# A change to a kernel

A Trainium2 kernel in raw Bass. Each change is traced through the code before it is run; then its result is given, and at the end why.

## The inputs

From the reference program:

~~~python
D_MODEL = 1024
BATCH = 1
SEQ = 512
DEPTH = 1
DEC_BATCH = 8
DEC_SEQ = 16
PAST_LEN = 512
CHUNK = 64
N_HEADS = 8
HEAD_DIM = 64
ATTN_WIDTH = N_HEADS * HEAD_DIM
CONV_WIDTH = 512
CONV_K = 3
Q_BLOCK = 128
N_GROUPS = 4
EXPERTS_PER_GROUP = 4
N_EXPERTS = N_GROUPS * EXPERTS_PER_GROUP
TOP_K = 2
D_EXPERT = 512
PLE_DIM = 256
EPS = 1e-6
IN_SIZES = (ATTN_WIDTH, ATTN_WIDTH, ATTN_WIDTH, CONV_WIDTH, CONV_WIDTH, CONV_WIDTH, D_MODEL, D_MODEL)
IN_TOTAL = sum(IN_SIZES)
kernel_name = "stickbreak_shortconv_hmoe_stream_step"
_drawn_inputs = setup_inputs
def setup_inputs(seed: int = 0) -> dict:
    key = jax.random.key(seed)
    ks = jax.random.split(key, 32)
    def nrm(k, shape, scale=1.0):
        return jax.random.normal(k, shape, jnp.float32) * scale
    L = DEPTH
    return {
        'x_prompt': nrm(ks[0], (BATCH, SEQ, D_MODEL)),
        'x_sample': nrm(ks[1], (DEC_BATCH, DEC_SEQ, D_MODEL)),
        'cache_k': nrm(ks[2], (L, DEC_BATCH, PAST_LEN, N_HEADS, HEAD_DIM)),
        'cache_v': nrm(ks[3], (L, DEC_BATCH, PAST_LEN, N_HEADS, HEAD_DIM)),
        'state_conv': nrm(ks[4], (L, DEC_BATCH, CONV_K - 1, CONV_WIDTH)),
        'p_prompt': nrm(ks[5], (L, BATCH, SEQ, PLE_DIM)),
        'p_sample': nrm(ks[6], (L, DEC_BATCH, DEC_SEQ, PLE_DIM)),
        'ln_mix': 1.0 + nrm(ks[7], (L, D_MODEL), 0.05),
        'w_in': nrm(ks[8], (L, D_MODEL, IN_TOTAL), D_MODEL ** -0.5),
        'q_norm': 1.0 + nrm(ks[9], (L, HEAD_DIM), 0.05),
        'k_norm': 1.0 + nrm(ks[10], (L, HEAD_DIM), 0.05),
        'conv_w': nrm(ks[11], (L, CONV_K, CONV_WIDTH), CONV_K ** -0.5),
        'w_attn_branch': nrm(ks[12], (L, ATTN_WIDTH, D_MODEL), ATTN_WIDTH ** -0.5),
        'w_conv_branch': nrm(ks[13], (L, CONV_WIDTH, D_MODEL), CONV_WIDTH ** -0.5),
        'w_out': nrm(ks[14], (L, D_MODEL, D_MODEL), D_MODEL ** -0.5),
        'ln_ffn': 1.0 + nrm(ks[15], (L, D_MODEL), 0.05),
        'w_router_group': nrm(ks[16], (L, D_MODEL, N_GROUPS), D_MODEL ** -0.5),
        'b_router_group': nrm(ks[17], (L, N_GROUPS), 0.01),
        'w_router_expert': nrm(ks[18], (L, D_MODEL, N_EXPERTS), D_MODEL ** -0.5),
        'b_router_expert': nrm(ks[19], (L, N_EXPERTS), 0.01),
        'w_exp_gate': nrm(ks[20], (L, N_EXPERTS, D_MODEL, D_EXPERT), D_MODEL ** -0.5),
        'w_exp_up': nrm(ks[21], (L, N_EXPERTS, D_MODEL, D_EXPERT), D_MODEL ** -0.5),
        'w_exp_down': nrm(ks[22], (L, N_EXPERTS, D_EXPERT, D_MODEL), D_EXPERT ** -0.5),
        'ln_ple': 1.0 + nrm(ks[23], (L, D_MODEL), 0.05),
        'w_ple_gate': nrm(ks[24], (L, D_MODEL, D_MODEL), D_MODEL ** -0.5),
        'w_ple_proj': nrm(ks[25], (L, PLE_DIM, D_MODEL), PLE_DIM ** -0.5),
    }
def setup_inputs(seed=0):
    import zlib
    import numpy as np
    out = dict(_drawn_inputs(seed))
    spreads = {}
    factors = {'q_norm': 4.24, 'b_router_group': 11.064, 'b_router_expert': 5.901, 'ln_ple': 7.294}
    for name, (base, spread) in spreads.items():
        noise = np.random.default_rng([zlib.crc32(name.encode()), seed]).standard_normal(out[name].shape)
        drawn = base * np.exp(spread * noise) if base else spread * noise
        out[name] = __import__('jax').numpy.asarray(drawn.astype(out[name].dtype))
    for name, factor in factors.items():
        out[name] = (out[name] * factor).astype(out[name].dtype)
    return out
~~~

## The kernel

This version passes the check below. Parts that the changes do not touch are left out, as marked.

~~~python
from contextlib import ExitStack
import numpy as np
import concourse.bass as bass
from concourse import mybir
F32, F32R, BF16, I32 = mybir.dt.float32, mybir.dt.float32r, mybir.dt.bfloat16, mybir.dt.int32
ACT, ALU, AX = mybir.ActivationFunctionType, mybir.AluOpType, mybir.AxisListType
P = 128
D = 1024
KD = D // P
TP, B, TS = 512, 8, 16
T = TP + B * TS
NT = T // P
W = 512
KW = W // P
H, HD = 8, 64
HP = H // 2
PAST = 512
KB = PAST // P
NG, EG = 4, 4
NE = NG * EG
FE = 512
PLE = 256
EPS = 1e-6
C = 128
OV_TILES = (T - C) // P
RING = 4
W_IN_COLS = [0, 1, 2, 4, 5, 3]
U_A, U_C, U_D, U_P, U_M, U_G = 0, 24, 48, 56, 58, 250
CH_A, CH_C, CH_D, CH_P, CH_G = 0, 6, 14, 16, 18
NSTREAM = 12
G_X, G_STATE, G_QK, G_CONV, G_PLE, G_R, G_F = 0, 10, 11, 21, 22, 27, 37
class Unit:
    def __init__(self, c, stride=0, k=0):
        self.c, self.stride, self.k, self.slot = c, stride, k, c % RING
    def plus(self, n):
        return Unit(self.c + n, self.stride, self.k)
    def count(self, less=0):
        return (self.c + 1 - less) + self.stride * self.k
    def turn16(self):
        return 16 * (self.c // RING + 1) + 16 * (self.stride // RING) * self.k
    def mm(self, less=0):
        return 5 * (self.c + 1 - less) + 5 * self.stride * self.k
def program(nc, I, O):
    ctx = ExitStack()
    with ctx:
        base = 16512
        cursor = [base]
        def at(name, shape, dt, off):
            return nc.alloc_sbuf_tensor_at(name, shape, dt, offset=off)
        def size(shape, dt=F32):
            n = 2 if dt == BF16 else 4
            for s in shape[1:]:
                n *= s
            return (n + 31) // 32 * 32
        def sb(name, shape, dt=F32):
            t = at(name, shape, dt, cursor[0])
            cursor[0] += size(shape, dt)
            return t
        class Region:
            def __init__(self, nbytes):
                self.start = cursor[0]
                self.end = self.start + nbytes
                cursor[0] += nbytes
            def lay(self, *specs):
                off, out = self.start, []
                for name, shape, dt in specs:
                    out.append(at(name, shape, dt, off))
                    off += size(shape, dt)
                assert off <= self.end, (specs, off, self.end)
                return out if len(out) > 1 else out[0]
# ... lines 71 to 73 left out
        before = sb("before", [P, P], BF16)
# ... lines 75 to 108 left out
        slotf = sb("slotf", [P, 4, 2, NT])
# ... lines 110 to 121 left out
        XR = Region(NT * D * 4)
        HT = Region(2 * KD * T * 4)
        CT = Region(2 * KW * T * 4)
        AT = Region(2 * KW * T * 4)
        QK = Region(2 * KW * T * 4)
        VV = Region(NT * W * 4)
        TAIL = Region(229344 - cursor[0])
# ... lines 129 to 138 left out
        up, us = TAIL.lay(("up", [P, KW, 2 + TP], F32), ("us", [P, KW, B, 2 + TS], F32))
# ... lines 140 to 162 left out
        NYG = 4
        yg = at("yg", [P, NYG, D], F32, VV.start)
        hn3, eo = QK.lay(("hn3", [P, 2, D], F32), ("eo", [P, 4, W], F32))
        bank = [ctx.enter_context(nc.psum_tensor(f"bank{i}", [P, 512], F32)) for i in range(8)]
        Xd = nc.dram_tensor("moe_rows", ((NE * C) + NE * OV_TILES * P, D), F32, kind="Internal").ap()
        Yd = nc.dram_tensor("moe_out", ((NE * C) + NE * OV_TILES * P, D), F32, kind="Internal").ap()
        def sem(name):
            return ctx.enter_context(nc.semaphore(name))
# ... lines 171 to 178 left out
        s_lo = sem("weights_lo")
# ... lines 180 to 254 left out
        s_o_pe = sem("overflow_products")
        s_o_act = sem("overflow_scalar")
        s_o_dve = sem("overflow_vector")
        s_o_st = sem("overflow_stored")
# ... lines 259 to 263 left out
        def load_unit(sp, u, src):
            if u.c >= RING:
                sp.wait_ge(s_lo, u.count(RING))
            sp.dma_start(raw[:, u.slot], src).then_inc(s_raw[u.slot], 16)
        def split_hi(act, u):
            act.wait_ge(s_raw[u.slot], u.turn16())
            if u.c >= RING:
                act.wait_ge(s_mm, u.mm(RING))
            nc.scalar.activation(whi[:, u.slot], raw[:, u.slot], ACT.Copy).then_inc(s_hi, 1)
        def split_lo(dve, u):
            dve.wait_ge(s_hi, u.count())
            nc.vector.tensor_tensor(out=wlo[:, u.slot], in0=raw[:, u.slot], in1=whi[:, u.slot].bitcast(F32),
                                    op=ALU.subtract).then_inc(s_lo, 1)
        def three(pe, out, a_hi, a_lo, b_hi, b_lo, first, last):
            pe.matmul(out, a_hi, b_hi, start=first, stop=False, skip_group_check=True)
            pe.matmul(out, a_lo, b_hi, start=False, stop=False, skip_group_check=True)
            return pe.matmul(out, a_hi, b_lo, start=False, stop=last, skip_group_check=True)
        def ring_bank(g):
            return bank[5 + g % 3]
        def rows(w, k0, col):
            return w[k0 * P:(k0 + 2) * P, col:col + W].rearrange("(k p) c -> p k c", p=P)
        def flat(name):
            return I[name].rearrange("o k n -> (o k) n")
        @block.sync
        def _(sp):
# ... lines 289 to 305 left out
            def cache(b, par, reuse):
                if reuse > 0:
                    sp.wait_ge(s_kt, 4 * b)
                sp.dma_start(kc[:, :, :], ck[:, bass.ds(b, 1)].rearrange("p o kb c -> p (o kb) c")).then_inc(s_kc, 16)
                if reuse > 1:
                    sp.wait_ge(s_avs, b - 1)
                sp.dma_start(vc[:, par], cv[:, bass.ds(b, 1)].rearrange("p o kb c -> p (o kb) c")).then_inc(s_vcl[par], 16)
                sp.dma_start(vn[:, par], vnew[bass.ds(b, 1)].rearrange("o s c -> s (o c)")).then_inc(s_vcl[par], 16)
# ... lines 314 to 350 left out
            dwn = I["w_exp_down"].rearrange("o e (k p) f -> p (o e) k f", p=P)
            def gate_up_src(e, j):
                return gup[j // 4][:, bass.ds(e, 1), 2 * (j % 4):2 * (j % 4) + 2].rearrange("p o k f -> p (o k) f")
            def down_src(e, j):
                return dwn[:, bass.ds(e, 1), 2 * (j % 2):2 * (j % 2) + 2,
                           (j // 2) * W:(j // 2 + 1) * W].rearrange("p o k f -> p (o k) f")
            for j in range(4):
                load_unit(sp, Unit(U_M + j), gate_up_src(0, j))
            sp.wait_ge(s_scat, 16 * 2 * NT)
            for e in range(2):
                sp.dma_start(xe[:, e], Xd[e * C:(e + 1) * C, :]).then_inc(s_xe[e], 16)
            for j in range(4, 8):
                load_unit(sp, Unit(U_M + j), gate_up_src(0, j))
            def expert_loads(e, par, rows_next=True):
                for j in range(4):
                    load_unit(sp, Unit(U_M - 4 + j, NSTREAM, e), gate_up_src(e, j))
                if rows_next:
                    sp.wait_ge(s_xt, 2 * e)
                    sp.dma_start(xe[:, 1 - par], Xd[bass.ds((e + 1) * C, C), :]).then_inc(s_xe[1 - par], 16)
                for j in range(4, 8):
                    load_unit(sp, Unit(U_M - 4 + j, NSTREAM, e), gate_up_src(e, j))
                for j in range(4):
                    load_unit(sp, Unit(U_M + 4 + j, NSTREAM, e), down_src(e - 1, j))
            with sp.Fori(0, NE // 2 - 1) as i:
                expert_loads(2 * i + 1, 1)
                expert_loads(2 * i + 2, 0)
            expert_loads(NE - 1, 1, rows_next=False)
            for j in range(4):
                load_unit(sp, Unit(U_G - 4 + j), down_src(NE - 1, j))
            sp.wait_ge(s_flag, 1)
            over = sp.value_load(flag[0:1, 0:1], min_val=0, max_val=1)
            with sp.If(over > 0):
                with sp.Fori(0, NE) as e:
                    with sp.Fori(0, OV_TILES) as o:
                        n = e * OV_TILES + o
                        sp.wait_ge(s_o_act, 3 * n + 3)
                        sp.dma_start(xe[:, 0], Xd[bass.ds(NE * C + n * P, P), :]).then_inc(s_o_x, 16)
                        for j in range(12):
                            if j >= RING:
                                sp.wait_ge(s_o_pe, 14 * n + j - 2)
                            sp.dma_start(raw[:, j % RING], gate_up_src(e, j) if j < 8 else down_src(e, j - 8)
                                         ).then_inc(s_o_raw[j % RING], 16)
            sp.dma_start(lnb[:, :], I["ln_ple"].to_broadcast([P, D])).then_inc(s_ln, 16)
            for i in range(8):
                load_unit(sp, Unit(U_G + i), rows(flat("w_ple_gate"), 2 * (i % 4), (i // 4) * W))
            for i in range(2 * NT):
                n, t = i // NT, i % NT
                dst = (O[0].rearrange("o (t p) d -> p (o t) d", p=P)[:, t] if t < NT - 1
                       else O[1].rearrange("b s d -> (b s) d"))
                sp.wait_ge(s_eo, i + 1)
                sp.dma_start(dst[:, n * W:(n + 1) * W], eo[:, i % 4]).then_inc(s_out[i % 4], 16)
            for i in range(4):
                sp.wait_ge(s_out[i], 16 * len(range(i, 2 * NT, 4)))
            sp.wait_ge(s_ko[0], 16 * 2)
            sp.wait_ge(s_ko[1], 16 * 3)
            sp.wait_ge(s_vout, 16 * NT)
            sp.wait_ge(s_ncvo, 32)
        @block.gpsimd
        def _(pool):
            pl_ = nc.gpsimd
            for tile, value in ((ident, 0.0), (um, -1.0), (neg, -1.0), (before, 1.0), (onesb, 1.0), (ones1, 1.0),
                                (mhalf, -0.5), (zero, 0.0)):
                pl_.memset(tile[:], value).then_inc(s_made, 1)
            pl_.memset(qbd[:], 0.0).then_inc(s_made, 1)
            pl_.iota(desc[:], pattern=[[-1, 4]], base=4, channel_multiplier=0,
                     allow_small_or_imprecise_dtypes=True).then_inc(s_made, 1)
            pl_.iota(eidx[:], pattern=[[1, NE]], base=0, channel_multiplier=0,
                     allow_small_or_imprecise_dtypes=True).then_inc(s_made, 1)
            pool.wait_ge(s_made, 11)
            pl_.affine_select(out=ident[:], in_=ident[:], compare_op=ALU.not_equal, fill=1.0, base=0,
                              pattern=[[-1, P]], channel_multiplier=1).then_inc(s_made, 1)
            pl_.affine_select(out=um[:], in_=um[:], compare_op=ALU.is_ge, fill=0.0, base=0,
                              pattern=[[-1, P]], channel_multiplier=1).then_inc(s_made, 1)
            pl_.affine_select(out=before[:], in_=before[:], compare_op=ALU.is_gt, fill=0.0, base=0,
                              pattern=[[1, P]], channel_multiplier=-1).then_inc(s_made, 1)
            with nc.allow_non_contiguous_dma(reason="small weights"):
                pool.dma_start(qkg[:, 0], I["q_norm"].to_broadcast([P, HD])).then_inc(s_const, 16)
                pool.dma_start(qkg[:, 1], I["k_norm"].to_broadcast([P, HD])).then_inc(s_const, 16)
            step = [0]
            def link(ins):
                step[0] += 1
                ins.then_inc(s_pc, 1)
                pool.wait_ge(s_pc, step[0])
            def row_rms(i):
                pool.wait_ge(s_sq, i + 1)
                link(pl_.tensor_scalar(rms[:, i:i + 1], ss[:, i:i + 1], 1.0 / D, EPS, ALU.mult, ALU.add))
                pl_.tensor_tensor(rr[:, i:i + 1], rms[:, i:i + 1], mhalf[:, 0:1], ALU.pow).then_inc(s_r, 1)
            for t in range(NT):
                row_rms(t)
            pool.wait_ge(s_const, 32)
            link(pl_.tensor_scalar(qkg[:, 0], qkg[:, 0], HD ** -0.5, 1.0, ALU.mult, ALU.mult))
            with nc.allow_non_contiguous_dma(reason="small weights"):
                for j in range(3):
# ... lines 444 to 455 left out
            def store_k(n):
                t = n - NT
                pool.wait_ge(s_qn2, n + 1)
                pool.dma_start(kp[:, t] if t < NT - 1 else ks, qn2[:, n % 2]).then_inc(s_ko[n % 2], 16)
            for n in range(2 * NT):
                pool.wait_ge(s_free, n + 1)
                if n:
                    pool.wait_ge(s_ssq, n)
                pl_.tensor_tensor(sqb[:, 0], zb[:, n % 2], zb[:, n % 2], ALU.mult).then_inc(s_qsq, 1)
                pool.wait_ge(s_ssq, n + 1)
                link(pl_.tensor_scalar(msq[:, n], ssq[:, n], 1.0 / HD, EPS, ALU.mult, ALU.add))
                pl_.tensor_tensor(rq[:, n], msq[:, n], mhalf[:, :], ALU.pow).then_inc(s_rq, 1)
                if n > NT:
# ... lines 469 to 473 left out
            with pool.Fori(0, NE) as e:
                pool.dma_start(Xd[bass.ds(e * C, C), :].rearrange("r (a b) -> r a b", b=P),
                               zero[:, None, :].to_broadcast([P, D // P, P])).then_inc(s_zero, 16)
            pool.wait_ge(s_free, 5 * 5)
            pl_.tensor_copy(cpk[:, :, 0:2], up[:, :, TP:TP + 2]).then_inc(s_cpk, 1)
# ... lines 479 to 497 left out
            def mask_softplus(b):
                pool.wait_ge(s_sps, 2 * b + 2)
                pl_.affine_select(out=spn[:], in_=spn[:], compare_op=ALU.is_gt, fill=0.0, base=0,
                                  pattern=[[0, H], [1, TS]], channel_multiplier=-1).then_inc(s_spn, 1)
            def mask_weights(b, par):
                pool.wait_ge(s_eas, 2 * b + 2)
                pl_.affine_select(out=an[:, par], in_=an[:, par], compare_op=ALU.is_gt, fill=0.0, base=0,
                                  pattern=[[0, H], [1, TS]], channel_multiplier=-1).then_inc(s_ams, 1)
# ... lines 506 to 517 left out
            with pool.If(over > 0):
                with pool.Fori(0, NE * OV_TILES) as o:
                    pool.dma_start(Xd[bass.ds(NE * C + o * P, P), :].rearrange("r (a b) -> r a b", b=P),
                                   zero[:, None, :].to_broadcast([P, D // P, P])).then_inc(s_zero, 16)
                pool.wait_ge(s_zero, 16 * (NE + NE * OV_TILES))
            pool.wait_ge(s_slot, 1)
            for t in range(NT):
                for k in range(2):
                    pool.indirect_dma_start(out=Xd[:, :], out_offset=bass.IndirectOffsetOnAxis(
                        ap=slot[:, k, t:t + 1], axis=0), in_=h2[:, t, :], in_offset=None).then_inc(s_scat, 16)
            def store_y(e, par):
                pool.wait_ge(s_y, 2 * e + 2)
                pool.dma_start(Yd[bass.ds(e * C, C), :], y[:, par]).then_inc(s_yo[par], 16)
# ... lines 531 to 533 left out
            with pool.If(over > 0):
                pl_.tensor_tensor(free_[0:1], ones1[0:1], ones1[0:1], ALU.add).then_inc(s_o_free, 1)
                with pool.Fori(0, NE * OV_TILES) as o:
                    pool.wait_ge(s_o_act, 3 * o + 6)
                    pool.dma_start(Yd[bass.ds(NE * C + o * P, P), :], y[:, 0]).then_inc(s_o_st, 16)
                    pool.wait_ge(s_o_st, 16 * o + 16)
                    pl_.tensor_tensor(free_[0:1], ones1[0:1], ones1[0:1], ALU.add).then_inc(s_o_free, 1)
            pool.wait_ge(s_yo[0], 16 * NE // 2)
            pool.wait_ge(s_yo[1], 16 * NE // 2)
            def gather(i, n_rows):
                if i >= 2 * NT:
                    return
                if i >= NYG:
                    pool.wait_ge(s_yu, i - NYG + 1)
                pool.indirect_dma_start(out=yg[:, i % NYG, :], out_offset=None, in_=Yd[0:n_rows, :],
                                        in_offset=bass.IndirectOffsetOnAxis(ap=slot[:, i % 2, i // 2:i // 2 + 1], axis=0)
                                        ).then_inc(s_yg[i % NYG], 16)
            def gather_all(n_rows):
                for i in range(NYG):
                    gather(i, n_rows)
                for t in range(NT):
                    gather(NYG + 2 * t, n_rows)
                    gather(NYG + 2 * t + 1, n_rows)
                    row_rms(2 * NT + t)
            at_step = step[0]
            with pool.If(over > 0):
                gather_all(NE * C + NE * OV_TILES * P)
            step[0] = at_step
            with pool.Else():
                gather_all(NE * C)
        @block.scalar
        def _(act):
            sc = nc.scalar
            hi = lambda u: split_hi(act, Unit(u))
            def square(i, out, wait_sem, value):
                act.wait_ge(wait_sem, value)
                if i % NT:
                    act.wait_ge(s_sq, i)
                sc.activation(out[:, :], x[:, i % NT], ACT.Square, accum_out=ss[:, i:i + 1]).then_inc(s_sq, 1)
# ... lines 573 to 576 left out
            def norm_hi(g, t, half):
                act.wait_ge(s_tr, g + 1)
                sc.activation(hh[:, 4 * half:4 * half + 4, t * P:(t + 1) * P],
                              ring_bank(g)[:, :].rearrange("p (k t) -> p k t", k=4), ACT.Copy).then_inc(s_trh, 1)
# ... lines 581 to 642 left out
            def keys_out(b):
                for kb in range(2):
                    act.wait_ge(s_kt, 4 * b + kb + 1)
                    act.wait_ge(s_zs, b)
                    sc.activation(ktc[:, kb], bank[kb][:, :].rearrange("p (h t) -> p h t", h=HP), ACT.Copy).then_inc(s_kta, 1)
            def logs(b, par):
                zs, zn = bank[4 + par][:, :], bank[6 + par][0:TS, 0:P]
                act.wait_ge(s_zs, b + 1)
                act.wait_ge(s_sps, 2 * b)
                sc.activation(tms[:], zs, ACT.Abs).then_inc(s_lns, 1)
                sc.activation(tmpn[:], zn, ACT.Abs).then_inc(s_lns, 1)
                act.wait_ge(s_lns, 6 * b + 2)
                sc.activation(tms[:], tms[:], ACT.Exp, scale=-1.0).then_inc(s_lns, 1)
                sc.activation(tmpn[:], tmpn[:], ACT.Exp, scale=-1.0).then_inc(s_lns, 1)
                act.wait_ge(s_lns, 6 * b + 4)
                sc.activation(tms[:], tms[:], ACT.Ln, bias=1.0).then_inc(s_lns, 1)
                sc.activation(tmpn[:], tmpn[:], ACT.Ln, bias=1.0).then_inc(s_lns, 1)
            def weights(b, par):
                act.wait_ge(s_accs, b + 1)
                act.wait_ge(s_avs, b)
                sc.activation(a_s[par][:], bank[4 + par][:, :], ACT.Exp).then_inc(s_eas, 1)
                sc.activation(an[:, par], bank[6 + par][0:TS, 0:P], ACT.Exp).then_inc(s_eas, 1)
# ... lines 665 to 723 left out
            def rows_hi(e):
                for half in range(2):
                    act.wait_ge(s_xt, 2 * e + half + 1)
                    sc.activation(xh[:, 4 * half:4 * half + 4], bank[4 + half][:, :].rearrange("p (k t) -> p k t", k=4),
                                  ACT.Copy).then_inc(s_xh, 1)
            def silu(e, last_gate_unit):
                act.wait_ge(s_mm, last_gate_unit.mm())
                act.wait_ge(s_hm, e)
                sc.activation(si[:, :], bank[0][:, :], ACT.Silu).then_inc(s_si, 1)
            def hidden_hi(e):
                act.wait_ge(s_ht, e + 1)
                sc.activation(mh[:, :, :], bank[6][:, :].rearrange("p (k t) -> p k t", k=4), ACT.Copy).then_inc(s_hth, 1)
            def out_rows(n, e, par, turn, unit):
                act.wait_ge(s_mm, unit.mm())
                act.wait_ge(s_yo[par], 16 * turn)
                sc.activation(y[:, par, n * W:(n + 1) * W], bank[2 + n][:, :], ACT.Copy).then_inc(s_y, 1)
# ... lines 740 to 745 left out
            rows_hi(1)
            def expert_scalar(e, par, turn, rows_next=True):
                u = lambda j: Unit(U_M - 4 + j, NSTREAM, e)
                for j in range(4, 8):
# ... lines 750 to 773 left out
            with act.If(over > 0):
                act.wait_ge(s_yo[0], 16 * NE // 2)
                act.wait_ge(s_hm, NE)
                sc.activation(si[:, 0:1], ss[:, 0:1], ACT.Copy).then_inc(s_o_act, 3)
                act.wait_ge(s_o_act, 3)
                with act.Fori(0, NE * OV_TILES) as o:
                    act.wait_ge(s_o_pe, 14 * o + 5)
                    sc.activation(si[:, :], bank[0][:, :], ACT.Silu).then_inc(s_o_act, 1)
                    act.wait_ge(s_o_free, o + 1)
                    for n in range(2):
                        act.wait_ge(s_o_pe, 14 * o + 12 + 2 * n)
                        sc.activation(y[:, 0, n * W:(n + 1) * W], bank[2 + n][:, :], ACT.Copy).then_inc(s_o_act, 1)
            for i in range(4):
                hi(U_G + i)
# ... lines 788 to 804 left out
        def _(dve):
            ve = nc.vector
            lo = lambda u: split_lo(dve, Unit(u))
            step = [0]
            def link(ins):
                step[0] += 1
                ins.then_inc(s_vc, 1)
                dve.wait_ge(s_vc, step[0])
            def tt(out, a, b, op):
                return ve.tensor_tensor(out=out, in0=a, in1=b, op=op)
            def norm_rows(i, out):
                dve.wait_ge(s_r, i + 1)
                return ve.scalar_tensor_tensor(out=out, in0=x[:, i % NT], scalar=rr[:, i:i + 1], in1=lnb[:, :],
                                               op0=ALU.mult, op1=ALU.mult)
            def norm_lo(g, t, half):
                dve.wait_ge(s_trh, trh(g))
                dst = (slice(4 * half, 4 * half + 4), slice(t * P, (t + 1) * P))
                tt(hl[:, dst[0], dst[1]], ring_bank(g)[:, :].rearrange("p (k t) -> p k t", k=4),
                   hh[:, dst[0], dst[1]].bitcast(F32), ALU.subtract).then_inc(s_trf, 1)
            def trh(g):
                return g + 1 if g < 10 else 10 + g - G_PLE + 1 if g < G_R else 15 + g - G_F + 1
# ... lines 826 to 841 left out
            def head_sums(n):
                dve.wait_ge(s_qsq, n + 1)
                ve.tensor_reduce(out=ssq[:, n], in_=sqb[:, 0].rearrange("p (h d) -> p h d", h=H), axis=AX.X,
                                 op=ALU.add).then_inc(s_ssq, 1)
                dve.wait_ge(s_rq, n + 1)
                if n:
                    dve.wait_ge(s_qn2, n)
                tt(qn1[:, 0].rearrange("p (h d) -> p h d", h=H), zb[:, n % 2].rearrange("p (h d) -> p h d", h=H),
                   rq[:, n, :, None].to_broadcast([P, H, HD]), ALU.mult).then_inc(s_qn1, 1)
            def head_normed(n):
                if n >= 2:
                    dve.wait_ge(s_tr, G_QK + n - 1)
                if n >= NT + 2:
                    dve.wait_ge(s_ko[n % 2], 16 * ((n - NT) // 2))
                dve.wait_ge(s_qn1, n + 1)
                tt(qn2[:, n % 2].rearrange("p (h d) -> p h d", h=H), qn1[:, 0].rearrange("p (h d) -> p h d", h=H),
                   qkg[:, n // NT, None, :].to_broadcast([P, H, HD]), ALU.mult).then_inc(s_qn2, 1)
            def qk_out(n):
                g = G_QK + n
                dve.wait_ge(s_tr, g + 1)
                dst = (qT if n < NT else kT)[:, :, (n % NT) * P:(n % NT + 1) * P]
                ve.tensor_copy(dst, ring_bank(g)[:, :].rearrange("p (j t) -> p j t", j=KW)).then_inc(s_trf, 1)
# ... lines 864 to 892 left out
            for j in range(NT):
                dve.wait_ge(s_mm, 5 * 20 if j >= 3 else 5 * 19 + j + 1)
                if j < KW:
                    tt(up[:, j, 2:2 + TP], bank[j][:, :], ccT[:, j, 0:TP], ALU.mult).then_inc(s_free, 1)
                else:
                    for jj in range(KW):
                        ins = tt(us[:, jj, :, 2:2 + TS], bank[4][:, jj * P:(jj + 1) * P].rearrange("p (b s) -> p b s", b=B),
                                 ccT[:, jj, TP:T].rearrange("p (b s) -> p b s", b=B), ALU.mult)
                    ins.then_inc(s_free, 1)
            lo(23)
# ... lines 903 to 905 left out
            def conv(j):
                outs = (yc[:, j, 0:TP], yc[:, j, TP:T].rearrange("p (b s) -> p b s", b=B))
                ins_ = (lambda s: up[:, j, s:s + TP], lambda s: us[:, j, :, s:s + TS])
                for s in range(3):
                    for n in range(2):
                        if s == 0:
                            ins = ve.tensor_scalar(outs[n], ins_[n](0), convw[:, 0, j:j + 1], None, ALU.mult)
                        else:
                            ins = ve.scalar_tensor_tensor(out=outs[n], in0=ins_[n](s), scalar=convw[:, s, j:j + 1],
                                                          in1=outs[n], op0=ALU.mult, op1=ALU.add)
                    link(ins)
            for j in range(KW):
                conv(j)
                if j < 3:
                    lo(24 + j)
            for j in range(NT):
                dve.wait_ge(s_mm, 5 * 24 if j >= 3 else 5 * 23 + j + 1)
                if j < KW:
                    tt(ccT[:, j, 0:TP], bank[j][:, :], yc[:, j, 0:TP], ALU.mult).then_inc(s_free, 1)
                else:
                    tt(ccT[:, :, TP:T], bank[4][:, :].rearrange("p (j t) -> p j t", j=KW), yc[:, :, TP:T],
                       ALU.mult).then_inc(s_free, 1)
            lo(27)
            for j in range(NT):
# ... lines 930 to 936 left out
            for h in range(H):
# ... lines 938 to 941 left out
                for i, width in enumerate((512, 512, 256)):
                    ve.scalar_tensor_tensor(out=out[:, 512 * i:512 * i + width], in0=zb3[i][:, 0:width], scalar=0.0,
                                            in1=tmp[:, 512 * i:512 * i + width], op0=ALU.max, op1=ALU.add
                                            ).then_inc(s_spr, 1)
                if h in (3, 5, 7):
# ... lines 947 to 953 left out
            def keys_out(b):
                for kb in (2, 3):
                    dve.wait_ge(s_kt, 4 * b + kb + 1)
                    dve.wait_ge(s_zs, b)
                    ve.tensor_copy(ktc[:, kb], bank[kb][:, :].rearrange("p (h t) -> p h t", h=HP)).then_inc(s_ktv, 1)
            def softplus(b, par):
                dve.wait_ge(s_lns, 6 * b + 6)
                dve.wait_ge(s_accs, b)
                for out, z, tmp in ((sps, bank[4 + par][:, :], tms), (spn, bank[6 + par][0:TS, 0:P], tmpn)):
                    ve.scalar_tensor_tensor(out=out[:], in0=z, scalar=0.0, in1=tmp[:], op0=ALU.max, op1=ALU.add
                                            ).then_inc(s_sps, 1)
            def keep(b, par):
                dve.wait_ge(s_avs, b + 1)
                o = bank[6 + par][:, P:2 * P].rearrange("p (h q) -> p h q", h=HP)
                ve.tensor_copy(af[0:HD, :, bass.ds(b * TS, TS)], o[0:HD, :, 0:TS]).then_inc(s_af, 1)
                ve.tensor_copy(af[HD:P, :, bass.ds(b * TS, TS)], o[HD:P, :, TS:]).then_inc(s_af, 1)
            def place(b, par, reuse):
                if reuse:
                    dve.wait_ge(s_zs, b - 1)
                q_b = qT[:, :, bass.ds(b * TS + TP, TS)]
                ve.tensor_copy(qbd[0:HD, par, :, 0:TS], q_b[0:HD]).then_inc(s_qb, 1)
                ve.tensor_copy(qbd[HD:P, par, :, TS:], q_b[HD:P]).then_inc(s_qb, 1)
                ve.tensor_copy(ktn[:, par], kT[:, :, bass.ds(b * TS + TP, TS)]).then_inc(s_qb, 1)
# ... lines 977 to 995 left out
            def merged_lo(k):
                dve.wait_ge(s_mh, k + 1)
                tt(hl[:, k], m[:, k], hh[:, k].bitcast(F32), ALU.subtract).then_inc(s_ml, 1)
            for n in range(2):
                for q, nu in enumerate((4, 2, 4, 2)):
# ... lines 1001 to 1004 left out
                    if q % 2:
                        dve.wait_ge(s_free, 5 * d)
                        for j in range(NT):
                            dve.wait_ge(s_mm, 5 * (u0 + nu) if j >= 3 else 5 * (u0 + nu - 1) + j + 1)
                            dst, row = (m, 4 * n) if q == 1 else (mt, 0)
                            if j < KW:
                                tt(dst[:, row + j, 0:TP], bank[j][:, :], sg[:, j, 0:TP], ALU.mult).then_inc(s_free, 1)
                            else:
                                tt(dst[:, row:row + KW, TP:T], bank[4][:, :].rearrange("p (j t) -> p j t", j=KW),
                                   sg[:, :, TP:T], ALU.mult).then_inc(s_free, 1)
                    if q == 3:
                        dve.wait_ge(s_free, 5 * d + 5)
                        for j in range(KW):
                            tt(m[:, 4 * n + j], m[:, 4 * n + j], mt[:, j], ALU.add).then_inc(s_m, 1)
                        dve.wait_ge(s_m, 4 * n + 4)
                    lo(u0 + nu + 3)
# ... lines 1021 to 1025 left out
            for n in range(2):
# ... lines 1027 to 1030 left out
                for t in range(NT):
                    dve.wait_ge(s_mm, 5 * (u0 + 3) + t + 1)
                    tt(x[:, t, n * W:(n + 1) * W], x[:, t, n * W:(n + 1) * W], bank[t][:, :], ALU.add).then_inc(s_free, 1)
                lo(u0 + 7)
                if n == 0:
# ... lines 1036 to 1040 left out
            def h2_out(t):
                for half in range(2):
                    g = G_R + 2 * t + half
                    dve.wait_ge(s_tr, g + 1)
                    ve.tensor_copy(h2T[:, 4 * half:4 * half + 4, t * P:(t + 1) * P],
                                   ring_bank(g)[:, :].rearrange("p (k t) -> p k t", k=4)).then_inc(s_trf, 1)
# ... lines 1047 to 1051 left out
            h2_out(NT - 1)
            def bc(a, n):
                return a[:, :, None].to_broadcast([P, NT, n])
            def top(logits, vmax, choice):
                link(ve.tensor_reduce(out=vmax[:], in_=logits, axis=AX.X, op=ALU.max))
                link(tt(cand[:], logits, bc(vmax, 4), ALU.is_ge))
                link(tt(cand[:], cand[:], desc[:, None, :].to_broadcast([P, NT, 4]), ALU.mult))
                link(ve.tensor_reduce(out=cm1[:], in_=cand[:], axis=AX.X, op=ALU.max))
                link(tt(choice, cand[:], bc(cm1, 4), ALU.is_equal))
            dve.wait_ge(s_rt, 1)
            link(tt(lg[:], bank[6][:, 0:NT * (NG + NE)].rearrange("p (t n) -> p t n", t=NT),
                    rbias[:, None, :].to_broadcast([P, NT, NG + NE]), ALU.add))
            top(lg[:, :, 0:NG], gmax, og[:])
            tt(gdiff[:], lg[:, :, 0:NG], bc(gmax, NG), ALU.subtract).then_inc(s_d, 1)
            link(tt(prod[:], lg[:, :, NG:].rearrange("p t (g j) -> p t j g", g=NG),
                    og[:, :, None, :].to_broadcast([P, NT, EG, NG]), ALU.mult))
            link(ve.tensor_reduce(out=lsel[:], in_=prod[:], axis=AX.X, op=ALU.add))
            top(lsel[:], v1, ok[:, 0])
            link(ve.scalar_tensor_tensor(out=lsel2[:], in0=ok[:, 0], scalar=-3.0e38, in1=lsel[:], op0=ALU.mult,
                                         op1=ALU.add))
            top(lsel2[:], v2, ok[:, 1])
            tt(vdiff[:], v2[:], v1[:], ALU.subtract).then_inc(s_d, 1)
            for k in range(2):
                ins = tt(Mk[:, k].rearrange("p t (g j) -> p t g j", g=NG), og[:, :, :, None].to_broadcast([P, NT, NG, EG]),
                         ok[:, k, :, None, :].to_broadcast([P, NT, NG, EG]), ALU.mult)
            link(ins)
            tt(Mb[:], Mk[:, 0], Mk[:, 1], ALU.add).then_inc(s_M, 1)
            dve.wait_ge(s_rx, 2)
            ve.tensor_reduce(out=gsum[:], in_=gexp[:], axis=AX.X, op=ALU.add)
            link(ve.tensor_scalar(vsum[:], vexp[:], 1.0, None, ALU.add))
            link(tt(gsum[:], gsum[:], vsum[:], ALU.mult))
            link(ve.reciprocal(gate[:, 0], gsum[:]))
            link(tt(gate[:, 1], gate[:, 0], vexp[:], ALU.mult))
            dve.wait_ge(s_rk, 1)
            link(ve.tensor_copy(rk[:], bank[6][:, P:P + NT * NE].rearrange("p (t e) -> p t e", t=NT)))
            for k in range(2):
                ins = tt(mr[:, k], Mk[:, k], rk[:], ALU.mult)
            link(ins)
            link(ve.tensor_reduce(out=slotf[:, 0], in_=mr[:], axis=AX.X, op=ALU.add))
            link(tt(mr[:].rearrange("p k t e -> p (k t) e"), Mk[:].rearrange("p k t e -> p (k t) e"),
                    eidx[:, None, :].to_broadcast([P, 2 * NT, NE]), ALU.mult))
            link(ve.tensor_reduce(out=slotf[:, 1], in_=mr[:], axis=AX.X, op=ALU.add))
            link(ve.tensor_scalar(slotf[:, 2], slotf[:, 0], float(C), None, ALU.is_ge))
            ve.tensor_reduce(out=ovm[:], in_=slotf[:, 2], axis=AX.XY, op=ALU.max).then_inc(s_ovm, 1)
            link(ve.tensor_scalar(slotf[:, 3], slotf[:, 1], float(T - 2 * C), float((NE - 1) * C), ALU.mult, ALU.add))
            link(tt(slotf[:, 3], slotf[:, 3], slotf[:, 2], ALU.mult))
            link(ve.scalar_tensor_tensor(out=slotf[:, 0], in0=slotf[:, 1], scalar=float(C), in1=slotf[:, 0],
                                         op0=ALU.mult, op1=ALU.add))
            tt(slot[:], slotf[:, 0], slotf[:, 3], ALU.add).then_inc(s_slot, 1)
            dve.wait_ge(s_ov, 1)
            ve.tensor_scalar(flag[0:1, 0:1], bank[7][0:1, 0:1], 1.0, None, ALU.min).then_inc(s_flag, 1)
            lo(60)
            lo(61)
            def rows_lo(e):
                for half in range(2):
                    dve.wait_ge(s_xh, 2 * e + half + 1)
                    tt(xl[:, 4 * half:4 * half + 4], bank[4 + half][:, :].rearrange("p (k t) -> p k t", k=4),
                       xh[:, 4 * half:4 * half + 4].bitcast(F32), ALU.subtract).then_inc(s_xl, 1)
            def hidden(e, last_up_unit):
                dve.wait_ge(s_mm, last_up_unit.mm())
                dve.wait_ge(s_si, e + 1)
                dve.wait_ge(s_ht, e)
                tt(hm[:, :], bank[1][:, :], si[:, :], ALU.mult).then_inc(s_hm, 1)
            def hidden_lo(e):
                dve.wait_ge(s_hth, e + 1)
                tt(ml[:, :, :], bank[6][:, :].rearrange("p (k t) -> p k t", k=4), mh[:, :, :].bitcast(F32),
                   ALU.subtract).then_inc(s_htl, 1)
            rows_lo(0)
            for j in range(4, 11):
                lo(U_M + j)
            hidden(0, Unit(U_M + 7))
            lo(U_M + 11)
            rows_lo(1)
            def expert_vector(e, rows_next=True):
                u = lambda j: Unit(U_M - 4 + j, NSTREAM, e)
                for j in range(4, 8):
                    split_lo(dve, u(j))
                hidden_lo(e - 1)
                for j in range(8, 11):
                    split_lo(dve, u(j))
                hidden(e, u(7))
                split_lo(dve, u(11))
                if rows_next:
                    rows_lo(e + 1)
                last = 16 if rows_next else 16
                for j in range(12, last):
                    split_lo(dve, u(j))
            with dve.Fori(1, NE - 1) as e:
                expert_vector(e)
            expert_vector(NE - 1, rows_next=False)
            hidden_lo(NE - 1)
            dve.wait_ge(s_flag, 1)
            over = dve.value_load(flag[0:1, 0:1], min_val=0, max_val=1)
            with dve.If(over > 0):
                ve.memset(cm1[:], 0.0).then_inc(s_o_dve, 3)
                with dve.Fori(0, NE * OV_TILES) as o:
                    dve.wait_ge(s_o_pe, 14 * o + 1)
                    for half in range(2):
                        ins = ve.tensor_copy(oxT[:, 4 * half:4 * half + 4],
                                             bank[4 + half][:, :].rearrange("p (k t) -> p k t", k=4))
                    ins.then_inc(s_o_dve, 1)
                    dve.wait_ge(s_o_pe, 14 * o + 9)
                    dve.wait_ge(s_o_act, 3 * o + 4)
                    tt(hm[:, :], bank[1][:, :], si[:, :], ALU.mult).then_inc(s_o_dve, 1)
                    dve.wait_ge(s_o_pe, 14 * o + 10)
                    ve.tensor_copy(omT[:, :, :], bank[6][:, :].rearrange("p (k t) -> p k t", k=4)).then_inc(s_o_dve, 1)
            for i in range(4):
                lo(U_G + i)
            dve.wait_ge(s_ln, 48)
            for t in range(NT):
                for k in range(2):
                    i = 2 * t + k
                    dve.wait_ge(s_yg[i % NYG], 16 * (i // NYG + 1))
                    dve.wait_ge(s_yu, i)
                    ve.scalar_tensor_tensor(out=x[:, t], in0=yg[:, i % NYG], scalar=gate[:, k, t:t + 1], in1=x[:, t],
                                            op0=ALU.mult, op1=ALU.add).then_inc(s_yu, 1)
                if t >= 2:
                    dve.wait_ge(s_tr, G_F + 2 * (t - 2) + 2)
                norm_rows(2 * NT + t, hn3[:, t % 2]).then_inc(s_hn, 1)
                if t:
                    for half in range(2):
                        norm_lo(G_F + 2 * (t - 1) + half, t - 1, half)
            for half in range(2):
                norm_lo(G_F + 2 * (NT - 1) + half, NT - 1, half)
            for n in range(2):
                if n == 0:
                    for i in range(4, 7):
                        lo(U_G + i)
                for t in range(NT):
                    i = n * NT + t
                    cols = slice(n * W, (n + 1) * W)
                    dve.wait_ge(s_free, 5 * CH_G + i + 1)
                    link(tt(eo[:, i % 4], eo[:, i % 4], pp[:, t, cols], ALU.mult))
                    tt(eo[:, i % 4], eo[:, i % 4], x[:, t, cols], ALU.add).then_inc(s_eo, 1)
                if n == 0:
                    lo(U_G + 7)
        @block.tensor
        def _(pe):
            def tr(g, pairs):
                if g >= 3:
                    pe.wait_ge(s_trf, g - 2)
                for out, src, idn in pairs:
                    ins = pe.transpose(out, src, idn)
                ins.then_inc(s_tr, 1)
            def tr_rows(g, src, n=4):
                tr(g, [(ring_bank(g)[:, q * P:(q + 1) * P], src[:, q * P:(q + 1) * P], ident[:, :]) for q in range(n)])
            def natural(u0, nu, d, a_hi, a_lo, before_unit=None, before_tile=None, free=True):
                for i in range(nu):
                    u = Unit(u0 + i)
# ... lines 1201 to 1234 left out
            def x_rows(t):
                pe.wait_ge(s_hn, t + 1)
                for half in range(2):
                    tr_rows(G_X + 2 * t + half, hn[:, t % 2, half * W:(half + 1) * W])
            pe.wait_ge(s_made, 14)
            x_rows(0)
            def q_tile(i, t):
                if i == 0:
                    if t + 1 < NT:
                        x_rows(t + 1)
                    pe.wait_ge(s_trf, 2 * t + 2)
# ... lines 1246 to 1249 left out
            def qk_rows(first):
                def before(i, t):
                    if t == 0 and i >= 2:
                        for n in ((0, 1), (2, 3))[i - 2]:
                            pe.wait_ge(s_qn2, first + n + 1)
                            tr_rows(G_QK + first + n, qn2[:, (first + n) % 2])
                return before
            def qk_last(first):
                pe.wait_ge(s_qn2, first + NT)
                tr_rows(G_QK + first + NT - 1, qn2[:, (first + NT - 1) % 2])
# ... lines 1260 to 1270 left out
            def zreg(h, i, skip=0):
                bk, o = region[i]
                return bank[3 * (h % 2) + bk][:, o + skip:o + width[i]]
            def scores(h):
                r = HD * (h % 2)
                if h >= 2:
                    pe.wait_ge(s_ea, 3 * (h - 1))
                for i in (0, 1, 3, 2):
                    ins = pe.matmul(zreg(h, i), kT[r:r + HD, h // 2, i * P:(i + 1) * P],
                                    qT[r:r + HD, h // 2, i * P:TP], start=i != 3, stop=False, skip_group_check=True)
                ins.then_inc(s_z, 1)
            def log_sums(h):
                t = sp1280[h % 2]
                pe.wait_ge(s_sp, 4 * h + 4)
                for i in range(4):
                    ins = pe.matmul(zreg(h, i), um[:, :], t[:, off[i]:off[i] + width[i]], start=False, stop=False,
                                    skip_group_check=True)
                    for later in range(i + 1, 4):
                        ins = pe.matmul(zreg(h, i, (later - i) * P), neg[:, :], t[:, off[later]:off[later] + width[later]],
                                        start=False, stop=later == 3, skip_group_check=True)
                ins.then_inc(s_acc, 1)
            def values(h):
                r, pair = HD * (h % 2), h // 2
                pe.wait_ge(s_am, 4 * h + 4)
                if pair >= 2:
                    pe.wait_ge(s_al, pair - 1)
                for i in range(4):
                    ins = pe.matmul(bank[6 + pair % 2][r:r + HD, i * P:TP], v[:, i, h * HD:(h + 1) * HD],
                                    a1280[h % 2][:, off[i]:off[i] + width[i]], start=i == 0, stop=i == 3,
                                    skip_group_check=True)
                ins.then_inc(s_av, 1)
# ... lines 1302 to 1333 left out
            def sums_values(b, par, turn):
# ... lines 1335 to 1337 left out
                for kb in range(1, KB):
                    pe.matmul(z[:, 0:kb * P], neg[:, :], sps[:, None, kb * P:(kb + 1) * P].to_broadcast([P, kb, P]),
                              start=False, stop=False, skip_group_check=True)
                pe.matmul(z[:, :], neg[0:TS, :], spn[:, None, :].to_broadcast([TS, KB, P]), start=False, stop=True,
                          skip_group_check=True)
                pe.matmul(bank[6 + par][0:TS, 0:P], um[0:TS, 0:TS], spn[:, :], start=False, stop=True,
# ... lines 1344 to 1397 left out
            def expert_rows(e, par, turn):
                pe.wait_ge(s_xe[par], 16 * turn + 16)
                for half in range(2):
                    if not (isinstance(e, int) and e == 0):
                        pe.wait_ge(s_xl, 2 * e - 1 + half)
                    for q in range(4):
                        ins = pe.transpose(bank[4 + half][:, q * P:(q + 1) * P],
                                           xe[:, par, (4 * half + q) * P:(4 * half + q + 1) * P], ident[:, :])
                    ins.then_inc(s_xt, 1)
            def product(u, out, a_hi, a_lo, k0, first, last):
                pe.wait_ge(s_lo, u.count())
                for kk in range(2):
                    ins = three(pe, out, a_hi[:, k0 + kk], a_lo[:, k0 + kk], whi[:, u.slot, kk], wlo[:, u.slot, kk],
                                first and kk == 0, last and kk == 1)
                ins.then_inc(s_mm, 5)
            def gate_or_up(u, e, which):
                if which == 0:
                    pe.wait_ge(s_xl, 2 * e + 2)
                    pe.wait_ge(s_si, e)
                else:
                    pe.wait_ge(s_hm, e)
                for i in range(4):
                    product(u.plus(i), bank[which][:, :], xh, xl, 2 * i, i == 0, i == 3)
            def hidden_rows(e):
                pe.wait_ge(s_hm, e + 1)
                pe.wait_ge(s_htl, e)
                for q in range(4):
                    ins = pe.transpose(bank[6][:, q * P:(q + 1) * P], hm[:, q * P:(q + 1) * P], ident[:, :])
                ins.then_inc(s_ht, 1)
            def down(u, e):
                pe.wait_ge(s_htl, e + 1)
                for n in range(2):
                    pe.wait_ge(s_y, 2 * e)
                    for i in range(2):
                        product(u.plus(2 * n + i), bank[2 + n][:, :], mh, ml, 2 * i, i == 0, i == 1)
# ... lines 1433 to 1436 left out
            expert_rows(1, 1, 0)
            def expert(e, par, turn, rows_next=True):
                u = Unit(U_M - 4, NSTREAM, e)
                gate_or_up(u, e, 0)
                hidden_rows(e - 1)
                gate_or_up(u.plus(4), e, 1)
                if rows_next:
                    expert_rows(e + 1, 1 - par, turn)
                down(u.plus(8), e - 1)
# ... lines 1446 to 1453 left out
            with pe.If(over > 0):
                with pe.Fori(0, NE * OV_TILES) as o:
                    pe.wait_ge(s_o_dve, 3 * o + 3)
                    pe.wait_ge(s_o_act, 3 * o + 3)
                    pe.wait_ge(s_o_x, 16 * o + 16)
                    for k in range(KD):
# ... lines 1460 to 1477 left out
            def rows3(t):
                pe.wait_ge(s_hn, 2 * NT + t + 1)
                for half in range(2):
                    tr_rows(G_F + 2 * t + half, hn3[:, t % 2, half * W:(half + 1) * W])
            def g_tile(i, t):
                if i == 0:
                    if t == 0:
                        rows3(0)
                    if t + 1 < NT:
                        rows3(t + 1)
                    pe.wait_ge(s_trf, G_F + 2 * t + 2)
            natural(U_G, 4, CH_G, hh, hl, before_tile=g_tile)
            natural(U_G + 4, 4, CH_G + 1, hh, hl)
def kernel(**inputs):
# ... lines 1492 to 1494 left out
    arrays, I = {}, {}
    for name, a in inputs.items():
        a = np.ascontiguousarray(a)
        arrays["in_" + name] = a
        I[name] = nc.dram_tensor("in_" + name, a.shape, mybir.dt.from_np(a.dtype), kind="ExternalInput").ap()
    shapes = [(1, TP, D), (B, TS, D), (1, 1, TP, H, HD), (1, 1, TP, H, HD), (1, 1, 2, W),
              (1, B, TS, H, HD), (1, B, TS, H, HD), (1, B, 2, W)]
    O = [nc.dram_tensor(f"out_{i}", s, F32, kind="ExternalOutput").ap() for i, s in enumerate(shapes)]
# ... lines 1503 to 1506 left out
~~~

## The check

Each version is built for the chip and then run in the instruction-level simulator with its race detector on. The run must end, and the outputs must be finite and agree with the reference within bounds. A version can fail by a data race, a semaphore race, a deadlock, NaN or inf, wrong values, a read of memory that it has not written, or a refusal by the build. The simulator fills memory that was never written with NaN and refuses most reads of bytes that still belong to an earlier tile.

## Change 1, to the kernel above

~~~diff
--- before.py
+++ after.py
@@ -390,6 +390,7 @@
                                 sp.wait_ge(s_o_pe, 14 * n + j - 2)
                             sp.dma_start(raw[:, j % RING], gate_up_src(e, j) if j < 8 else down_src(e, j - 8)
                                          ).then_inc(s_o_raw[j % RING], 16)
+                sp.wait_ge(s_o_act, 3 * NE * OV_TILES + 3)
             sp.dma_start(lnb[:, :], I["ln_ple"].to_broadcast([P, D])).then_inc(s_ln, 16)
             for i in range(8):
                 load_unit(sp, Unit(U_G + i), rows(flat("w_ple_gate"), 2 * (i % 4), (i // 4) * W))
@@ -1091,9 +1092,9 @@
             link(tt(mr[:].rearrange("p k t e -> p (k t) e"), Mk[:].rearrange("p k t e -> p (k t) e"),
                     eidx[:, None, :].to_broadcast([P, 2 * NT, NE]), ALU.mult))
             link(ve.tensor_reduce(out=slotf[:, 1], in_=mr[:], axis=AX.X, op=ALU.add))
-            link(ve.tensor_scalar(slotf[:, 2], slotf[:, 0], float(C), None, ALU.is_ge))
+            link(ve.tensor_scalar(slotf[:, 2], slotf[:, 0], 64.0, None, ALU.is_ge))
             ve.tensor_reduce(out=ovm[:], in_=slotf[:, 2], axis=AX.XY, op=ALU.max).then_inc(s_ovm, 1)
-            link(ve.tensor_scalar(slotf[:, 3], slotf[:, 1], float(T - 2 * C), float((NE - 1) * C), ALU.mult, ALU.add))
+            link(ve.tensor_scalar(slotf[:, 3], slotf[:, 1], float(T - 2 * C), float(NE * C - 64), ALU.mult, ALU.add))
             link(tt(slotf[:, 3], slotf[:, 3], slotf[:, 2], ALU.mult))
             link(ve.scalar_tensor_tensor(out=slotf[:, 0], in0=slotf[:, 1], scalar=float(C), in1=slotf[:, 0],
                                          op0=ALU.mult, op1=ALU.add))
@@ -1133,8 +1134,7 @@
                 split_lo(dve, u(11))
                 if rows_next:
                     rows_lo(e + 1)
-                last = 16 if rows_next else 16
-                for j in range(12, last):
+                for j in range(12, 16):
                     split_lo(dve, u(j))
             with dve.Fori(1, NE - 1) as e:
                 expert_vector(e)
~~~

### Trace

1. Hunks in order.
   - Sync queue: `sp.wait_ge(s_o_act, 3 * NE * OV_TILES + 3)` is added after the overflow loops, inside `sp.If(over > 0)`. It touches only `s_o_act`.
   - Vector: the overflow threshold in `slotf[:, 2]` goes from 128 to 64.0.
   - Vector: the constant of `slotf[:, 3]` goes from `(NE - 1) * C` = 1920 to `NE * C - 64` = 1984.
   - Vector: `range(12, last)` becomes `range(12, 16)`. Both arms of `last` were 16, so nothing changes.

2. Slot arithmetic. T = 640, C = 128, OV_TILES = 4, NE = 16.
   - Rank r below 64 in expert e gives slot 128e + r.
   - Otherwise slot = 128e + r + 384e + 1984 = 2048 + 512e + (r - 64).
   - e = 0, r = 64 gives 2048, the first overflow row. e = 7, r = 100 gives 5668, inside expert 7's rows 5632 to 6143. e = 15, r = 64 gives 9728.
   - Xd and Yd have 2048 + 16*4*128 = 10240 rows.

3. Can r - 64 exceed 511? Rank 576 would be needed, with 576 of 640 tokens ahead in one expert. There are 1280 choices over 16 experts, mean 80. Biases of spread about 0.11 and 0.06 against logits of spread about 1 do not bring that about. The bound is narrower than before but not met.

4. The mean of 80 exceeds 64, so some rank reaches 64: `ovm` has ones and `flag` is 1. The overflow branch certainly runs and must be traced whole.

5. Who writes the rows? Primary rows are zeroed through `s_zero`; overflow rows are zeroed in `pool.If`, with a wait on 16*(16 + 64) = 1280, before the scatter. Rows 64 to 127 of each primary block therefore hold zeros. Sync waits on `s_scat` before any `xe` load, so overflow loads see scattered data.

6. Overflow counts.
   - `s_o_act`: 3 from the dummy `si` copy, then one silu and two y copies per tile: 3 + 3*64 = 195.
   - The added wait asks for 3*64 + 3 = 195, met exactly.
   - Vector: `memset` adds 3, then 3 per tile. Tensor's `3 * o + 3` is met at o = 0 by 3 and at o = 63 by 192.
   - Tensor: 14 per tile. The printed waits fit rows at +1, gate +2 to +5, up +6 to +9, hidden rows +10, down +11 to +14. The issuing lines are partly left out.

7. Does `raw` reuse race inside the loop? At j = 4 the wait is 14n + 2, gate product 0 done; at j = 11 it is 14n + 9, up product 3 done. At the next tile, `3 * n + 3` includes the y copy that waits for 14o + 14, so all down products are done. Slots and `xe[:, 0]` are free.

8. Does the first tile overwrite `raw` while units 246 to 249 are still being split? Sync first waits for `s_o_act` 3, behind Scalar's earlier work, `s_hm` 16 and `s_yo[0]` 128. The `split_lo` of 246 to 249 follows `hidden(15)` on Vector, so `s_hm` alone does not cover it. Scalar's handling of expert 15's output is left out; an `out_rows` there would wait on `s_mm` of unit 249, which needs its `wlo`. This cannot be settled from the printed lines, and they show no fault.

9. After the loops, `load_unit(U_G + i)` overwrites `raw` behind only `s_lo`, already met. Down products of tile 63 could still be reading it. The added wait at 195 requires the copy after `s_o_pe` 14*63 + 14 = 896, closing that hazard.

10. Can the added wait deadlock? Scalar at tile o needs `s_o_free` o + 1. Pool gives 1 first, then one per stored tile, waiting at `3 * o + 6`: 6 at o = 0, 195 at o = 63. None of these needs Sync's later `lnb` or U_G loads. All Sync loads of tile 63 are issued before its wait. No cycle.

11. Shared tiles. `hm` waits for up (+9) and silu (`3 * o + 4`). The next silu needs products that follow Tensor's `s_o_dve` wait, so `si` has been read. y is rewritten only after `s_o_st`. The Trainium skill's PSUM page says engines collide on the same bank and quadrant: banks 4, 5, 0, 1, 6, 2 and 3 are re-entered only after `s_o_dve` and `s_o_act` for the previous tile.

12. The gather uses all 10240 rows of Yd. Every one of the 64 overflow tiles is stored and Pool waits `16 * o + 16` each time; `s_yo` covers the primary part. `yg` is written after 195 too, so any aliasing with overflow operands is harmless on this path. `step[0]` is reset between the branches, so `s_pc` agrees.

13. Operands: the two changed immediates are fp32 scalars on SBUF tiles, and the integers stay below 2^24, exact.

14. Forecast: the slot map is consistent and the counts close. The riskiest access is the `raw` reload for U_G after tile 63, closed by the added `sp.wait_ge`. What remains is the now certain overflow path, whose middle lines are left out. A pass is expected.

Verdict before the run: it passes the check (chance of passing: 77 in 100).

### Result

The version passed the check.

## Why change 1 passed

A near version failed with a data race:

~~~text
RaceCondition: Single-core race (core 0)
WRITE(raw_104) without proper synchronization with prior op WRITE(raw_104) that updates overflow_raw_loaded2 to 3072, but this WRITE only waited on overflow_raw_loaded2 >= 3056. Both are SDMA packets (numbered per (queue, engine) ring, over the whole run, in the order their producers registered them): prior is packets on HWDGE queue of SP (qSPDynamicHW) engines 0,1,2,3,4,5,6,7,8,9,10,11,12,13,14,15 (#1135 on engine 0); current is packets on HWDGE queue of SP (qSPDynamicHW) engines 0,1,2,3,4,5,6,7,8,9,10,11,12,13,14,15 (#1138 on engine 0): same ring (engine 0), but no packet from #1135 up to (n [cut]
[cut]
~~~

From that version to this one:

~~~diff
--- before.py
+++ after.py
@@ -391,4 +391,5 @@
                             sp.dma_start(raw[:, j % RING], gate_up_src(e, j) if j < 8 else down_src(e, j - 8)
                                          ).then_inc(s_o_raw[j % RING], 16)
+                sp.wait_ge(s_o_act, 3 * NE * OV_TILES + 3)
             sp.dma_start(lnb[:, :], I["ln_ple"].to_broadcast([P, D])).then_inc(s_ln, 16)
             for i in range(8):
@@ -1134,6 +1135,5 @@
                 if rows_next:
                     rows_lo(e + 1)
-                last = 16 if rows_next else 16
-                for j in range(12, last):
+                for j in range(12, 16):
                     split_lo(dve, u(j))
             with dve.Fori(1, NE - 1) as e:
~~~

The threshold of 64 sends rows to overflow on these inputs: 1280 choices over 16 experts average 80. The `If` arm therefore runs, and its weakest place is its exit. Tile 63 issues its last `raw` loads for j = 8 to 11 into slots 0 to 3. Sync's last wait there is `14 * n + j - 2` at j = 11, that is 891, up product 3, which covers nothing of the down units. Next comes `load_unit` for U_G = 250, slot 250 % 4 = 2, behind only `s_lo`.

The near version shows it. `overflow_raw_loaded2` rises by 16 three times a tile, so 3 * 64 * 16 = 3072 is tile 63's j = 10. The next writer had only 3056, j = 6, behind it. The message's #1135 and #1138 fit j = 10, j = 11, `lnb` and unit 250. It does not name the source lines, so unit 250 is likely.

The added `sp.wait_ge(s_o_act, 3 * NE * OV_TILES + 3)` asks for 195, which the last y copy reaches after `s_o_pe` 896. All down products, and so their loads, are then finished; Tensor's wait on those loads is in left-out lines. The deciding rule is in the message and the DMA skill page alike: the same ring does not order two writes. The reload lines also stand in the starting kernel, where rank 128 is likely never reached, so the arm is likely skipped (not run).

On a chip. No chip run of this version is shown, and a pass in the simulator leaves that open.

The trace in hindsight. The forecast was right. Step 9 decided it: it found the unguarded U_G reload and the wait at 195 that closes it. It named the reading side, "Down products of tile 63 could still be reading it"; the message names the unfinished load itself, and the same wait covers both.

One phrase in step 9 is false: `s_lo`, "already met", holds only for i = 0 to 3; i = 4 to 7 wait for 251 to 254, splits made later. The counts 195, 896, 1280 and 9728 recompute.

Step 8 was left open on expert 15's output, in left-out lines; the pass settles it for this simulated run. Steps 6 and 11 rest on partly left-out Tensor lines.

To carry over. When a changed threshold makes a rarely taken branch run, check the branch's exit: the first DMA after it that rewrites a buffer must wait for the branch's last loads into that buffer and their compute readers, since sharing a queue does not order the writes.
